# A change to a kernel

A Trainium2 kernel in raw Bass. Each change is traced through the code before it is run; then its result is given, and at the end why.

## The inputs

From the reference program:

~~~python
D_MODEL = 1024
BATCH = 1
SEQ = 512
DEPTH = 1
HEAD_DIM = 64
HEADS_PER_GROUP = 4
DILATED_GROUPS = ((128, 1), (512, 4), (2048, 16))
N_GROUPS = len(DILATED_GROUPS)
N_ATTN_HEADS = N_GROUPS * HEADS_PER_GROUP
ATTN_WIDTH = N_ATTN_HEADS * HEAD_DIM
ATTN_OUT_WIDTH = HEADS_PER_GROUP * HEAD_DIM
ROT_DIM = HEAD_DIM // 4
ROPE_THETA = 500000.0
BLOCK = 128
POOL_WINDOWS = (2, 4, 8, 16)
POOL_GROUP_WIDTH = 128
POOL_WIDTH = len(POOL_WINDOWS) * POOL_GROUP_WIDTH
N_BRANCHES = 2
IN_WIDTH = 3 * ATTN_WIDTH + POOL_WIDTH + N_BRANCHES * D_MODEL
D_FF = 2816
RMS_EPS = 1e-6
DEPTH_2 = 2
CHUNK = 64
N_MIXERS = 2
N_HEADS = 16
HEAD_DIM_2 = D_MODEL // N_HEADS
IDX_HEADS = 8
IDX_DIM = 64
TOPK_MAX = 256
Q_BLOCK = 128
ROPE_THETA_2 = 10000.0
SSM_GROUP = 16
N_GROUPS_2 = D_MODEL // SSM_GROUP
SSM_STATE = 64
CONV_W = 3
EPS = 1e-6
NEG = -1e30
N_ATTN = (DEPTH_2 + 1) // 2
N_SSM = DEPTH_2 // 2
IN_COLS = 3 * D_MODEL + IDX_HEADS * IDX_DIM + IDX_DIM + IDX_HEADS
def setup_inputs(seed=0):
    out = dict(first_inputs(seed))
    for name, value in second_inputs(seed + 1).items():
        if name != "x":
            out[name + "_2"] = value
    return out
def setup_inputs(seed=0):
    import zlib
    import numpy as np
    out = dict(_drawn_inputs(seed))
    spreads = {}
    factors = {'ffn1_norm': 5.332,
     'mix_norm': 5.013,
     'pool_scale': 5.573,
     'ffn2_norm': 6.749,
     'norm_mix_2': 8.0,
     'norm_ffn_2': 6.393,
     'attn_q_gain_2': 8.0,
     'attn_k_gain_2': 8.0,
     'ssm_a_re_2': 64.0,
     'ssm_a_im_2': 35.64,
     'ssm_log_dt_2': 43.32,
     'ssm_b_re_2': 46.888,
     'ssm_b_im_2': 48.896,
     'ssm_c_re_2': 46.64,
     'ssm_c_im_2': 51.92,
     'ffn_conv_b_2': 6.872}
    for name, (base, spread) in spreads.items():
        noise = np.random.default_rng([zlib.crc32(name.encode()), seed]).standard_normal(out[name].shape)
        drawn = base * np.exp(spread * noise) if base else spread * noise
        out[name] = __import__('jax').numpy.asarray(drawn.astype(out[name].dtype))
    for name, factor in factors.items():
        out[name] = (out[name] * factor).astype(out[name].dtype)
    return out
~~~

## The kernel

This version passes the check below. Parts that the changes do not touch are left out, as marked.

~~~python
from contextlib import ExitStack
import numpy as np
import concourse.bass as bass
from concourse import mybir
F32 = mybir.dt.float32
I32 = mybir.dt.int32
ALU = mybir.AluOpType
ACT = mybir.ActivationFunctionType
AX = mybir.AxisListType
P = 128
T = 512
D = 1024
KC = D // P
F = 2816
FC = F // P
NB = T // P
EPS = 1e-6
RING = 4
WCOL = 256
# ... lines 20 to 22 left out
NP = FC // 2
HALF = T // 2
HD = 64
# ... lines 26 to 42 left out
def shape_constants():
# ... lines 44 to 71 left out
    first = band & (kj >= P)
# ... lines 73 to 101 left out
VROWS = {}
VTILES = 6
def vector_rows():
    at = 0
# ... lines 106 to 108 left out
        VROWS[name] = at
# ... lines 110 to 116 left out
def vector_columns(inputs):
# ... lines 118 to 127 left out
    for name in ("attn_q_gain_2", "attn_k_gain_2"):
        gain = np.asarray(inputs[name]).reshape(2, HD // 2)
# ... lines 130 to 139 left out
INNER = ((2, 3, 4), (2, 3, 4), (2, 3), (2, 3))
# ... lines 141 to 186 left out
NORM_OF_FFN = (0, 2, 5, 7)
# ... lines 188 to 252 left out
UNITS = attention_units()
def build(nc, a, out, stop=None):
    ctx = ExitStack()
    with ctx:
        def sb(name, shape, dt=F32):
            return ctx.enter_context(nc.sbuf_tensor(name, shape, dt))
        def sem(name):
            return ctx.enter_context(nc.semaphore(name))
        xT = sb("xT", [P, KC, T])
        hT = sb("hT", [P, KC, T])
        ring = sb("ring", [P, RING, SLOT])
        const = sb("const", [P, NCONST])
        vcol = sb("vcol", [P, VTILES, P])
        mod = sb("mod", [P, 96])
        modg = sb("modg", [P, 32])
        poolw = sb("poolw", [P, 4, P])
# ... lines 269 to 275 stand in the diff
        extra = sb("extra", [P, 3 * P])
        ps = ctx.enter_context(nc.psum_tensor("ps", [P, 8, T], F32))
        def C(name, rows=P):
            lo, hi = CONST[name]
            return const[0:rows, lo:hi]
        def vec(name, k):
            row = VROWS[name] + k
            if name == "ffn_conv_w_2":
# ... lines 284 to 290 stand in the diff
            def __init__(self, start=0):
                self.at = start
            def take(self, n):
                self.at += n
                assert self.at <= 24576, self.at
                return phase[:, self.at - n:self.at]
        gT = phase[:, 0:FC * T]
        cond_row = phase[:, 20480:20480 + D]
        ada_slab = [phase[:, 21504 + j * D:21504 + (j + 1) * D] for j in range(3)]
        u2 = sb("u2", [P, 2, HALF])
        hx = phase[:, FC * T:FC * T + 3 * (KC // 2) * HALF].rearrange("p (s c t) -> p s c t", s=3, c=KC // 2)
        quadrants = [act_t[:, 2 * w:2 * w + 2, :].rearrange("p j t -> p (j t)") for w in range(2)]
        convolved = [[sq[:, 0, :], sq[:, 1, :]], [acc[:, :], rs[:, :]]]
# ... lines 304 to 310 left out
        def inner_pieces(k):
            flat = [phase[:, FC * T - 4 * P:FC * T], poolw[:, :, :].rearrange("p g d -> p (g d)"), masks[:, 0:12 * P]]
            if k < 2:
                flat += [sq[:, :, :].rearrange("p j t -> p (j t)"), acc[:, :], rs[:, :]]
            else:
                flat += [phase[:, RING_TOP:RING_TOP + 16 * P]]
            return [x[:, at:at + 2 * P].rearrange("p (c x) -> p c x", c=2) for x in flat
                    for at in range(0, x.shape[1], 2 * P)]
# ... lines 319 to 327 left out
        def gx(r, s):
            at = FC * T + 3 * (KC // 2) * HALF + 3 * HALF * r if r < 8 else FC * T + 3 * HALF * (r - 8)
            return phase[:, at + HALF * s:at + HALF * (s + 1)]
# ... lines 331 to 360 left out
        w_loaded = [sem(f"w_loaded{i}") for i in range(RING)]
        tile_done = sem("tile_done")
        x_ready = sem("x_ready")
        sq_ready = sem("sq_ready")
        sq_added = sem("sq_added")
        sum_done = sem("sum_done")
        root_done = sem("root_done")
        rinv_done = sem("rinv_done")
        spread_done = sem("spread_done")
        sq2_ready = sem("sq2_ready")
        sq2_added = sem("sq2_added")
        gains2_done = sem("gains2_done")
# ... lines 373 to 424 left out
        quad = sem("quadrant_steps")
# ... lines 426 to 430 left out
        def load_slot(sp, n, src, dst_cols=None):
            if n >= RING:
                sp.wait_ge(tile_done, FREES[n - RING])
            _, c, w = src.shape
            dst = ring[:, n % RING, 0:c * w].rearrange("p (c w) -> p c w", c=c)
            sp.dma_start(dst, src).then_inc(w_loaded[n % RING], 16)
# ... lines 437 to 443 left out
        def strassen_loads(sp, k, wa, wb, wd, b_off, after_first=None, before_down=None):
            n0 = SLOT0[f"ffn{k}"]
            wa, wb, wd = feat(wa), feat(wb), feat(wd)
            for b in range(NP):
                load_slot(sp, n0 + 2 * b, wa[:, :, b * WCOL:(b + 1) * WCOL])
                load_slot(sp, n0 + 2 * b + 1, wb[:, :, b_off + b * WCOL:b_off + (b + 1) * WCOL])
                if b == 1 and after_first is not None:
# ... lines 451 to 459 left out
        def wtile(n, c, chunks, lo, hi):
            width = {KC: WCOL, FC // 2: WCOL}[chunks]
# ... lines 462 to 464 left out
        def down_pe(pe, k, after_half=None):
            n0, e0 = SLOT0[f"ffn{k}"], TILE0[f"ffn{k}"]
            norm, p0 = NORM_OF_FFN[k], FC * k
            nd = n0 + FC
            for q in range(4):
                for s in range(2):
                    slot_wait(pe, nd + 2 * q + s)
                    for t in range(2):
                        m = 2 * q + t
                        if s == 0 and q >= 2:
                            pe.wait_ge(x_ready, KC * norm + m - 3)
# ... lines 476 to 596 left out
        def strassen_up_pe(pe, k):
            n0, e0 = SLOT0[f"ffn{k}"], TILE0[f"ffn{k}"]
            norm, h0 = NORM_OF_FFN[k], h_before(NORM_OF_FFN[k])
# ... lines 600 to 603 left out
            def inner(p, w, name):
# ... lines 605 to 617 left out
                if p == 1 and name in ("P5", "P6", "P7", "P4"):
                    if w == 4:
                        pe.wait_ge(last_mixed, 4 * k + ("P5", "P6", "P4", "P7").index(name) + 1)
                    else:
                        pe.wait_ge(in_mixed, 8 * k + 2 * ("P5", "P6", "P7", "P4").index(name) + 2)
# ... lines 623 to 672 left out
        def strassen_down_pe(pe, k, between=None):
# ... lines 674 to 678 left out
            for q in range(KC // 2):
                bank_of = {name: 4 * (q % 2) + b for name, b in
                           (("P1", 0), ("P2", 0), ("P6", 1), ("P7", 2), ("P4", 2), ("P5", 3), ("P3", 3))}
                for half, names in enumerate((("P1", "P6", "P7", "P5"), ("P2", "P4", "P3"))):
                    for g, (lo, hi) in enumerate(GROUPS):
                        n, last = n0 + 3 * q + g, hi == NP
# ... lines 685 to 727 left out
        def first_step(dve, k, w, step):
# ... lines 729 to 741 left out
            else:
                dst, b = ((c21, bank + 2), (c12, bank + 3))[step - 4]
                ins = dve.tensor_tensor(dst, u, ps[:, b, 0:HALF], ALU.add)
            ins.then_inc(quad, 1)
        def pair_step(dve, k, p, step):
# ... lines 747 to 757 left out
            def add(dst, x, y):
                dve.tensor_tensor(dst, x, y, ALU.add).then_inc(quad, 1)
# ... lines 760 to 842 left out
        def g_mix_last_dve(dve, k):
            last = (4, "P3") if 4 in INNER[k] else (1, "P4")
            dve.wait_ge(tile_done, TILE0[f"ffn{k}"] + EVENTS[k][("up", NP - 1) + last])
# ... lines 846 to 850 left out
        def strassen_silu_act(act, k, after=lambda p: None):
            e0, p0 = TILE0[f"ffn{k}"], FC * k
            def first(p, w):
# ... lines 854 to 895 left out
        def strassen_silu_dve(dve, k, after=lambda p: None):
# ... lines 897 to 907 left out
            for p in range(NP):
# ... lines 909 to 920 left out
                else:
                    for step in range(1, 26):
# ... lines 923 to 925 left out
                        if step in SLAB_BEHIND:
                            ada_slab_dve(dve, k, 4 * p - 2 + SLAB_BEHIND.index(step))
# ... lines 928 to 934 left out
        def strassen_down_act(act, k, after=lambda q: None):
# ... lines 936 to 944 left out
        def strassen_residual_dve(dve, k, factor, add=None):
            e0 = TILE0[f"ffn{k}"]
            u, c22 = u2[:, 0, :], u2[:, 1, :]
            for q in range(KC // 2):
# ... lines 949 to 953 left out
                def quadrant(tile, t, x):
                    dst = xT[:, tile, t * HALF:(t + 1) * HALF]
                    return dve.scalar_tensor_tensor(dst, x, factor(tile), dst, ALU.mult, ALU.add)
# ... lines 957 to 959 left out
                one, two = 2 * q + 1, 2 * q
# ... lines 961 to 965 left out
                quadrant(two, 0, u).then_inc(quad, 1)
                quadrant(one, 1, u).then_inc(quad, 1)
# ... lines 968 to 977 left out
                quadrant(two, 1, c22).then_inc(quad, 1)
                slab(3)
                done("P2")
                quadrant(one, 0, ps[:, bank, 0:HALF]).then_inc(quad, 1)
                done("P4")
                quadrant(two, 0, ps[:, bank + 2, 0:HALF]).then_inc(x_ready, 1)
                if q and add is not None:
                    add(2 * q - 1)
                done("P3")
# ... lines 987 to 992 stand in the diff
            o = nth(n)
            if n:
                act.wait_ge(x_ready, KC * (n - 1) + m + 1)
# ... lines 996 to 1053 stand in the diff
            keep_warm(pe, NORM_BANK + 1, WARM[1])
            pe.wait_ge(rinv_done, RINV[nth(n)])
# ... lines 1056 to 1071 stand in the diff
            def to_order(x):
# ... lines 1073 to 1080 stand in the diff
            if o:
                dve.wait_ge(spread_done, SPREADS[o] - 1)
            spread_dve(dve, rs, "rinv").then_inc(rinv_done, 1)
            dve.wait_ge(spread_done, SPREADS[o])
            for c in range(KC):
                dve.scalar_tensor_tensor(to_order(hT[:, c, :]), from_natural(xT[:, c, :]), gain(c),
                                         from_natural(ps[:, NORM_BANK + 1, :]), ALU.mult, ALU.mult)\
                    .then_inc(signal, 1)
        def square_final(act, m):
            if m == 0:
                act.wait_ge(gated, 2 * FC)
            if m >= 2:
                act.wait_ge(sq2_added, m - 1)
            act.activation(sq2[:, m % 2, :], xT[:, m, :], ACT.Square, scale=vec("final_norm", m))\
                .then_inc(sq2_ready, 1)
        def add_square_final(dve, m):
            dve.wait_ge(sq2_ready, m + 1)
            if m == 0:
                dve.tensor_copy(acc2, sq2[:, 0, :]).then_inc(sq2_added, 1)
            else:
                dve.wait_ge(sq2_added, m)
# ... lines 1102 to 1119 stand in the diff
                at[0] += 1
# ... lines 1121 to 1142 stand in the diff
                                         ALU.mult, ALU.mult).then_inc(h_scaled, 1)
            dve.wait_ge(spread_done, 5)
# ... lines 1145 to 1151 stand in the diff
            for c in range(KC):
                act.wait_ge(h_scaled, first + c + 1)
                act.activation(hT[:, c, :], hT[:, c, :], ACT.Identity, bias=shift(c)).then_inc(h_ready, 1)
                if after is not None:
                    after(c)
        SLABS = 6 * KC
        def cond_load(act, l):
            act.dma_start(cond_row, a["c_2"].to_broadcast([P, D])).then_inc(cond_loaded, 16)
# ... lines 1160 to 1172 left out
        def ada_slab_dve(dve, l, s):
# ... lines 1174 to 1178 left out
            dve.tensor_tensor_reduce(slab, slab, cond, 1.0, vcol[:, 1, at:at + 1], ALU.mult, ALU.add,
                                     mod[:, at:at + 1]).then_inc(ada_step, 1)
        def ada_mod_dve(dve, l):
            dve.wait_ge(ada_step, SLABS * (l + 1))
            for part, name in ((1, "norm_mix_2"), (4, "norm_ffn_2")):
                row = VROWS[name] + KC * l
                dve.scalar_tensor_tensor(modg[:, KC * (2 * l + part // 4):KC * (2 * l + part // 4 + 1)],
                                         mod[:, (6 * l + part) * KC:(6 * l + part + 1) * KC], 1.0,
                                         vcol[:, 0, row:row + KC], ALU.add, ALU.mult).then_inc(mod_done, 1)
# ... lines 1188 to 1193 left out
        def out_combine_pool(pool, at, n, q, steps=range(4)):
# ... lines 1195 to 1210 left out
        def out_mix_dve(dve, at, c, b11, b12, b21, b22, t1, t2, t4, steps=range(4)):
# ... lines 1212 to 1222 left out
        def outputs_pe(pe, at, n0, x0, right, first):
            banks = {"P1": 0, "P2": 0, "P6": 1, "P7": 2, "P4": 2, "P5": 3, "P3": 3}
            for q in range(KC // 2):
                n, i = n0 + q, 28 * at + 7 * q
                for name in ("P1", "P6", "P7", "P5", "P2", "P4", "P3"):
# ... lines 1228 to 1244 left out
                    for c in range(KC // 2):
                        if q == 0 and name == "P1":
                            first(c)
                        elif q == 0:
                            pe.wait_ge(o_mixed, 4 * (KC // 2 * at + c + 1))
                        mm = pe.matmul(ps[:, out_bases(q) + banks[name], 0:HALF], left[:, c], right(name, c),
                                       start=(name in ("P1", "P6", "P7", "P5") and c == 0), stop=(c == KC // 2 - 1),
                                       skip_group_check=True)
# ... lines 1253 to 1264 left out
        def outputs_dve(dve, at, norm, e, factor):
            u, c22 = u2[:, 0, :], u2[:, 1, :]
            for q in range(KC // 2):
                bank, one, two = out_bases(q), 2 * q + 1, 2 * q
                def step(n):
                    return 28 * at + 7 * q + n
                def done(n):
                    dve.wait_ge(tile_done, e + 7 * q + n)
                def quadrant(tile, t, x):
                    dst = xT[:, tile, t * HALF:(t + 1) * HALF]
                    return dve.scalar_tensor_tensor(dst, x, factor(tile), dst, ALU.mult, ALU.add)
# ... lines 1276 to 1279 left out
                quadrant(two, 0, u).then_inc(o_quad, 1)
                quadrant(one, 1, u).then_inc(o_quad, 1)
# ... lines 1282 to 1287 left out
                quadrant(two, 1, c22).then_inc(o_quad, 1)
                done(5)
                quadrant(one, 0, ps[:, bank, 0:HALF]).then_inc(o_quad, 1)
                done(6)
# ... lines 1292 to 1300 stand in the diff
                to, of = part * 32, (part ^ 1) * 32
                act.activation(dst[to:to + 32], src[of:of + 32], ACT.Copy).then_inc(signal, 1)
        e1, n1 = TILE0["mix1"], SLOT0["mix1"]
        E_SLOTS, E_PZ, E_BR, E_OUT1 = 12, 110, 114, 130
# ... lines 1305 to 1328 left out
        def mix1_first_values(pe, c):
# ... lines 1330 to 1333 left out
            for i in range(NB):
# ... lines 1335 to 1340 left out
        def mix1_norm_pe(pe):
# ... lines 1342 to 1344 left out
            mix1_first_values(pe, 2)
            mix1_first_values(pe, 3)
            pe.wait_ge(rinv_done, RINV[1])
            pe.matmul(ps[:, NORM_BANK + 1, :], C("ones"), rs[:, :], start=True, stop=True).then_inc(spread_done, 1)
# ... lines 1349 to 1356 stand in the diff
            dve.wait_ge(spread_done, SPREADS[1] - 1)
            spread_dve(dve, rs, "rinv").then_inc(rinv_done, 1)
            dve.wait_ge(spread_done, SPREADS[1])
            for c in range(KC):
                if c < KC - 1:
                    dve.wait_ge(v_chunks, c + 1)
                else:
                    dve.wait_ge(tile_done, e1 + NB)
                dve.tensor_tensor(hT[:, c, :], hT[:, c, :], ps[:, NORM_BANK + 1, :], ALU.mult).then_inc(h_ready, 1)
        def mix1_pe(pe):
            def gemm(out, n, t, src, chunks=KC, first=None):
                for c in range(chunks):
                    if first is not None:
                        first(c)
                    mm = pe.matmul(out, wtile(n, c, KC, t * P, (t + 1) * P), src(c),
# ... lines 1372 to 1389 left out
            def part(s, name, banks):
# ... lines 1391 to 1405 left out
                for c in range(KC // 2):
                    mm = pe.matmul(ps[:, bank, 0:HALF], left[:, c], right[name](c),
                                   start=(name in ("P1", "P6", "P7", "P5") and c == 0), stop=(c == KC // 2 - 1),
                                   skip_group_check=True)
                mm.then_inc(tile_done, 1)
            for s in range(6):
                base = 4 if s % 2 == 0 else 0
                for name in PRODUCTS:
                    if s == 1 and name in ("P1", "P6", "P7", "P5"):
                        pe.wait_ge(evac1, 9 + PRODUCTS.index(name))
# ... lines 1416 to 1545 left out
        def mix1_act(act):
            act.wait_ge(rinv_done, RINV[1] - 1)
# ... lines 1548 to 1554 left out
            def first(s, bank):
# ... lines 1556 to 1575 left out
            for u in range(NU + 1):
# ... lines 1577 to 1583 left out
                if u < NU:
                    act.wait_ge(s_soft, 3 * u + 3)
                    act.activation(s1[:, u % 2, :], s1[:, u % 2, :], ACT.Exp, scale=HD ** -0.5).then_inc(s_exp, 1)
# ... lines 1587 to 1589 left out
                if u % 2 == 0 and g >= 1:
                    act.wait_ge(m_quad, 5 * (6 + g))
                    one, two = gates[2 * g - 2], gates[2 * g - 1]
                    act.activation(one[:, HALF:], one[:, HALF:], ACT.Exp, scale=-1.0).then_inc(m_gexp, 1)
                    act.activation(two, two, ACT.Exp, scale=-1.0).then_inc(m_gexp, 1)
                if u % 2 == 0 and u < NU:
                    first(6 + g, 0)
                if u % 2 == 1:
                    act.wait_ge(tile_done, e1 + E_SLOTS + 7 * (6 + g) + 5)
                    act.activation(gates[2 * g][:, 0:HALF], ps[:, 0, 0:HALF], ACT.Exp, scale=-1.0).then_inc(m_gexp, 1)
            act.wait_ge(s_strow, 1)
            for k in range(6):
                dst, src = rows[k], ps[0:HPG, 2 + k, :]
                if k >= 2:
                    dst, src = by_residue(dst), natural(src)
                act.activation(dst, src, ACT.Copy).then_inc(s_stc, 1)
            for g in range(G1):
                act.wait_ge(s_w, 3 + g)
                act.activation(rows[2 * g], rows[2 * g], ACT.Exp, scale=HD ** -0.5).then_inc(s_wexp, 1)
# ... lines 1609 to 1611 left out
            for g in range(4):
                act.wait_ge(s_py, g + 1)
                act.activation(hT[:, g, :], ps[:, g % 2, :], ACT.Identity, scale=vec("pool_scale", g)).then_inc(s_pyc, 1)
        def mix1_dve(dve):
# ... lines 1616 to 1676 left out
            def soft(u):
                s, m, _, mask, b = parts(u)
# ... lines 1679 to 1685 left out
                dve.tensor_reduce(m, s, AX.X, ALU.max).then_inc(s_soft, 1)
                dve.wait_ge(s_soft, 3 * u + 2)
                dve.tensor_tensor(s, s, m.unsqueeze(2).to_broadcast([P, b, T // b]), ALU.subtract).then_inc(s_soft, 1)
            def total(u):
                s, _, l, _, _ = parts(u)
                dve.wait_ge(s_exp, u + 1)
                dve.tensor_reduce(l, s, AX.X, ALU.add).then_inc(s_sum, 1)
            def gate(u):
# ... lines 1694 to 1696 left out
                dve.reciprocal(gates[u], gates[u]).then_inc(s_gate, 1)
            for u in range(NU + 2):
# ... lines 1699 to 1707 left out
                if u >= 2 and (u == NU + 1 or (UNITS[u - 2][0], UNITS[u - 2][1] // 2) !=
                               (UNITS[u - 1][0], UNITS[u - 1][1] // 2)):
                    g, h, _ = UNITS[u - 2]
                    o = 3 * (h // 2) + g
                    dve.wait_ge(s_pv, u - 1)
                    dst, src = og1[:, o, :], ps[:, 2 + o % 2, :]
                    if g:
                        dst, src = by_residue(dst), natural(src)
                    dve.tensor_copy(dst, src).then_inc(s_og, 1)
                if u < NU:
                    one, two = gates[u // 2 * 2], gates[u // 2 * 2 + 1]
# ... lines 1719 to 1738 left out
            dve.reciprocal(tot, tot).then_inc(s_w, 1)
# ... lines 1740 to 1754 left out
            for m in range(KC):
# ... lines 1756 to 1758 left out
                dve.tensor_tensor(act_t[:, m % 2, :], ps[:, m % 2, :], gates[KC + m], ALU.mult).then_inc(s_merge, 1)
# ... lines 1760 to 1775 left out
        def mix1_pool(pool):
# ... lines 1777 to 1794 left out
            for g, win in enumerate(POOLS):
                pool.wait_ge(evac1, C_PZ + g + 1)
                cur, lag, k = pool_x[g], 1, 0
                while lag < win:
                    dst = pool_s[k % 2]
# ... lines 1800 to 1804 left out
                mean = pool_s[k % 2]
                pool.tensor_scalar(mean[:, PAD:], cur[:, PAD:], 1.0 / win, 0.0, ALU.mult, ALU.add).then_inc(s_pool, 1)
# ... lines 1807 to 1850 left out
        def tables_act(act):
            act.wait_ge(s_ang, 8)
            act.activation(C("sin"), C("cos"), ACT.Sin, scale=C("half_sign")).then_inc(s_sin, 1)
            act.activation(C("cos"), C("cos"), ACT.Abs).then_inc(s_sin, 1)
            act.wait_ge(s_sin, 2)
            act.activation(C("cos"), C("cos"), ACT.Sin, bias=C("half_pi"), scale=-1.0).then_inc(s_sin, 1)
# ... lines 1857 to 1931 left out
        def mix2_pe(pe):
# ... lines 1933 to 1940 left out
            for t in range(4):
                if t % 2 == 0:
                    slot_wait(pe, n2 + t // 2)
                gemm(ps[:, t, :], n2 + t // 2, t % 2, lambda c: hT[:, c, :],
                     first=(lambda c: pe.wait_ge(h_ready, hn + c + 1)) if t == 0 else None)
# ... lines 1946 to 2385 left out
        GC = 16
# ... lines 2387 to 2390 left out
        CA = [ca_flat[:, n * PAIRS * 5 * GC:(n + 1) * PAIRS * 5 * GC].rearrange("p (j i c) -> p j i c", j=PAIRS, i=5)
# ... lines 2392 to 2394 left out
        CT = [direct_flat[:, n * KC * P:(n + 1) * KC * P].rearrange("p (c s) -> p c s", c=KC) for n in range(2)]
        NPAR = 20
        par = r3.take(NPAR * PAIRS).rearrange("p (k j) -> p k j", k=NPAR)
        DECAY, TURNS = 0, 1
# ... lines 2399 to 2451 left out
        def ssm_loads(sp):
# ... lines 2453 to 2462 left out
            for n, name in enumerate(("ssm_b_re_2", "ssm_b_im_2")):
                src = a[name][0].rearrange("(u g j) s c -> g j s u c", g=2, j=2)
# ... lines 2465 to 2476 left out
        def ssm_place_direct(sp):
            sp.wait_ge(s_drow, 4)
            sp.wait_ge(s_zero, 1)
            for j in range(2):
                for u in range(2):
                    for g in range(2):
                        for l in range(STRIDE):
                            src = 32 * (2 * u + g) + GC * j
# ... lines 2485 to 2499 left out
            def step(ins):
                at[0] += 1
                ins.then_inc(s_small, 1)
                dve.wait_ge(s_small, at[0])
# ... lines 2504 to 2555 left out
        def ssm_narrow(eng, n, signal):
            eng.wait_ge(s_parc, 7)
            src = CT[n].rearrange("p c (v j x) -> p c v j x", v=4, j=2)
            dst = CA[n].rearrange("p (c v) i x -> p c v i x", v=4)
# ... lines 2560 to 2609 left out
        def ssm_turned_act(act, step):
            act.wait_ge(s_par, step + 1)
            if step == 0:
                for n in range(2):
                    for b in range(2):
                        act.activation(CT[n][:, 4 * b:4 * b + 4, :],
                                       ps[:, 4 + 2 * n + b, :].rearrange("p (c s) -> p c s", c=4), ACT.Copy,
                                       scale=1.0 - 2.0 * n).then_inc(s_parc, 1)
            elif step == 1:
                both = ps[:, 4:7, :].rearrange("p b (k x) -> p (b k) x", x=HD)
# ... lines 2620 to 2661 left out
        def ssm_skip_dve(dve):
            dve.tensor_reduce(own_row, C("ident").rearrange("p (b x) -> p x b", x=GC), AX.X, ALU.add).then_inc(s_drow, 1)
            dve.wait_ge(s_drow, 1)
            gain = vcol[:, VROWS["ssm_d_2"] // P, VROWS["ssm_d_2"] % P:VROWS["ssm_d_2"] % P + KC]
            dve.tensor_copy(skip_rows, gain.unsqueeze(2).to_broadcast([P, KC, GC])).then_inc(s_drow, 1)
# ... lines 2667 to 2751 left out
        def ssm_pe(pe):
# ... lines 2753 to 2774 left out
            for c in range(SSM_UNITS + 2):
# ... lines 2776 to 2801 left out
                if c >= 2:
# ... lines 2803 to 2805 left out
                    for n in range(3):
                        for t, half, cols in each():
                            mm = pe.matmul(ps[half, y_bank(v), cols], CA[n // 2][half, 4 * v + t, 1:5, :],
                                           state[v % 2][half, n, t, :], start=False, stop=(n == 2),
                                           skip_group_check=True)
# ... lines 2811 to 2814 left out
            def product(b, w, name):
# ... lines 2816 to 2840 left out
                for c in range(KC // 2):
                    if b == 1 and w == 0 and name in MIXED_OF:
                        pe.wait_ge(o_mixed, 4 * (2 * (KC // 2) + c) + MIXED_OF[name])
                    mm = pe.matmul(ps[:, bank, 0:HALF], left[:, c], glu_right(name, c),
                                   start=(name in ("P1", "P6", "P7", "P5") and c == 0), stop=(c == KC // 2 - 1),
                                   skip_group_check=True)
# ... lines 2847 to 2859 left out
        def nearest(act, u):
# ... lines 2861 to 2863 left out
            for j in range(4):
                act.activation(frac[:, b, j * NK:(j + 1) * NK], steps, ACT.Copy,
                               scale=par[:, TURNS, 4 * u + j:4 * u + j + 1]).then_inc(s_near, 1)
            act.wait_ge(s_near, 6 * u + 4)
            act.activation(near[:, b, :], frac[:, b, :], ACT.Identity, bias=C("magic")[:, 0:1]).then_inc(s_near, 1)
            act.wait_ge(s_near, 6 * u + 5)
            act.activation(near[:, b, :], near[:, b, :], ACT.Identity, bias=C("magic")[:, 1:2]).then_inc(s_near, 1)
        def table(act, u):
# ... lines 2872 to 2876 left out
            act.activation(sinT[u % 3], frac[:, b, :], ACT.Sin, scale=TURN).then_inc(s_tab, 1)
            act.activation(near[:, b, :], frac[:, b, :], ACT.Abs).then_inc(s_tab, 1)
            act.wait_ge(s_tab, 3 * u + 2)
            act.activation(cosT[u % 3], near[:, b, :], ACT.Sin, bias=C("half_pi"), scale=-TURN).then_inc(s_tab, 1)
# ... lines 2881 to 2889 left out
        def ssm_act(act):
# ... lines 2891 to 2906 left out
            def first(b, w):
# ... lines 2908 to 2932 left out
        def ssm_dve(dve):
# ... lines 2934 to 2981 left out
            def quad_step(b, w, step):
# ... lines 2983 to 2994 left out
                else:
                    dst, bank_at = ((c21, bank + 2), (c12, bank + 3))[step - 4]
# ... lines 2997 to 3044 left out
                pool.tensor_scalar(x[:, j * NK:(j + 1) * NK], C("ones"), par[:, DECAY, 4 * u + j:4 * u + j + 1], 0.0,
                                   ALU.mult, ALU.add).then_inc(s_decay, 1)
# ... lines 3047 to 3088 left out
        def out_stores(sp):
            for m in range(KC):
                sp.wait_ge(x_ready, 7 * KC + m + 1)
                sp.dma_start(out[m * P:(m + 1) * P, :], xT[:, m, :]).then_inc(s_out, 16)
            sp.wait_ge(s_out, 16 * KC)
        def positions_load(sp):
            sp.wait_ge(sum_done, 3)
# ... lines 3096 to 3101 left out
        def on(stage):
            return stop is None or stage <= stop
        @block.sync
        def _(sp):
            for m in range(0, KC, 2):
                sp.dma_start(xT[:, m:m + 2, :], feat(a["x"])[:, m:m + 2, :]).then_inc(s_x[m // 2], 16)
            sp.dma_start(const[:, 0:FIRST_CONST], a["shape_constants"][:, 0:FIRST_CONST]).then_inc(s_const, 16)
            sp.dma_start(vcol[:, :, :], a["vectors"]).then_inc(s_vcol, 16)
# ... lines 3110 to 3125 left out
                strassen_loads(sp, 3, up[1], up[1], a["ffn_w_down_2"][1], F)
            if stop is None:
                out_stores(sp)
            if stop is not None:
                sp.wait_ge(x_ready, KC * {0: 1, 1: 2, 2: 3, 3: 5, 4: 6, 5: 7}[stop])
        @block.tensor
        def _(pe):
            pe.wait_ge(s_const, 16)
            norm_pe(pe, 0)
            strassen_up_pe(pe, 0)
            strassen_down_pe(pe, 0)
            mix1_norm_pe(pe)
            if on(1):
                pe.wait_ge(s_late, 32)
# ... lines 3140 to 3160 left out
        def _(act):
# ... lines 3162 to 3165 left out
            def square_and_gain(q):
                for m in range(2 * q, 2 * q + 2):
                    square(act, 1, m)
                    act.activation(hT[:, m, :], xT[:, m, :], ACT.Copy, scale=vec("mix_norm", m)).then_inc(h_scaled, 1)
# ... lines 3170 to 3178 left out
                outputs_act(act, 0, e1 + E_OUT1, lambda m: square(act, 2, m))
                norm_act(act, 2)
            if on(2):
                strassen_silu_act(act, 1, lambda p: tables_act(act) if p == 8 else None)
# ... lines 3183 to 3189 stand in the diff
                shift_act(act, 4, KC, lambda c: shift_of(0, 0, c))
                mix2_act(act)
                outputs_act(act, 1, e2 + E2_OUT, lambda m: square(act, 5, m))
                norm_act(act, 5)
# ... lines 3194 to 3212 left out
                norm_act(act, 7)
                shift_act(act, 7, 4 * KC, lambda c: shift_of(1, 3, c))
            if on(6):
                strassen_conv_act(act, 3)
                strassen_down_act(act, 3)
        @block.vector
        def _(dve):
# ... lines 3220 to 3225 stand in the diff
            strassen_residual_dve(dve, 0, lambda m: 0.5, lambda m: add_square(dve, 1, m))
            mix1_norm_dve(dve)
            if on(1):
                dve.wait_ge(s_late, 32)
                mix1_dve(dve)
                norm_dve(dve, 2, lambda c: vec("ffn2_norm", c))
            if on(2):
# ... lines 3233 to 3240 stand in the diff
                mix2_dve(dve)
                norm_dve(dve, 5, lambda c: modg[:, KC + c:KC + c + 1], shifted=True)
            if on(4):
                h_mix_dve(dve, 2)
# ... lines 3245 to 3257 left out
        def _(pool):
# ... lines 3259 to 3277 left out
def kernel(**inputs):
# ... lines 3279 to 3284 left out
    for name in INPUTS + list(laid_out):
# ... lines 3286 to 3292 left out
        args[name] = nc.dram_tensor(f"in_{name}", x.shape, mybir.dt.from_np(x.dtype), kind="ExternalInput").ap()
    out = nc.dram_tensor("out", (D, T), F32, kind="ExternalOutput").ap()
# ... lines 3295 to 3297 left out
~~~

## The check

Each version is built for the chip and then run in the instruction-level simulator with its race detector on. The run must end, and the outputs must be finite and agree with the reference within bounds. A version can fail by a data race, a semaphore race, a deadlock, NaN or inf, wrong values, a read of memory that it has not written, or a refusal by the build. The simulator fills memory that was never written with NaN and refuses most reads of bytes that still belong to an earlier tile. The race detector takes semaphore waits and drains, with what follows from them, as order. Queue order serves between TensorE's matmuls and transposes, except in the row-tile case below; on another engine it does not order a compute instruction's write after an earlier compute instruction's read, whatever the distance. It also counts as data races, when nothing orders them, two engines on one PSUM bank and 32-partition quadrant, reads included; two matmuls from different row tiles of one tiling mode into one bank and quadrant; and two Pool instructions in which different Q7 cores both read or both write the same 16 partitions, the cores being counted from each operand's start partition. A wait on an engine's compute instruction covers its earlier compute instructions. Most reads of SBUF or PSUM bytes last written under another tensor's name are refused, padding included.

## Change 1, to the kernel above

~~~diff
--- before.py
+++ after.py
@@ -269,7 +269,7 @@
         acc = sb("acc", [P, T])
         sq = sb("sq", [P, 2, T])
         rs = sb("rs", [P, T])
-        norm_small = sb("norm_small", [P, 6 * NB])
+        norm_small = sb("norm_small", [P, 7 * NB])
         gains2 = sb("gains2", [P, KC])
         act_t = sb("act_t", [P, 4, T])
         phase = sb("phase", [P, 24576])
@@ -284,7 +284,7 @@
                 row = VROWS[name] + P * (k // CONV_ROWS) + k % CONV_ROWS
             return vcol[:, row // P, row % P:row % P + 1]
         def small(name):
-            k = ("mean", "root", "rinv", "mean2", "root2", "rinv2").index(name)
+            k = ("both", "root", "rinv", "final_columns", "root2", "rinv2").index(name)
             return norm_small[:, k * NB:(k + 1) * NB]
         sq2, acc2 = act_t[:, 0:2, :], act_t[:, 2, :]
         class Region:
@@ -987,6 +987,8 @@
                 quadrant(one, 1, ps[:, bank + 3, 0:HALF]).then_inc(x_ready, 1)
                 if add is not None:
                     add(2 * q)
+        SUMMED = [KC - 1, KC - 1, KC - 1, KC - 2, KC - 1, KC - 1, KC - 1]
+        ADDED = [sum(SUMMED[:o]) for o in range(8)]
         def nth(n):
             return n if n < 4 else n - 1
         def square(act, n, m):
@@ -996,58 +998,67 @@
             else:
                 act.wait_ge(s_x[m // 2], 16)
             if m >= 2:
-                act.wait_ge(sq_added, (KC - 1) * o + m - 1)
+                act.wait_ge(sq_added, ADDED[o] + m - 1)
             elif o:
-                act.wait_ge(*((sq_added, (KC - 1) * o) if m == 0 else (sum_done, o)))
+                act.wait_ge(sum_done, o)
             act.activation(sq[:, m % 2, :], xT[:, m, :], ACT.Square).then_inc(sq_ready, 1)
         def add_square(dve, n, m):
-            if m == KC - 1:
+            if m >= SUMMED[nth(n)]:
                 return
             o = nth(n)
             dve.wait_ge(sq_ready, KC * o + m + 1)
             if m == 0:
                 if o:
                     dve.wait_ge(sum_done, o)
-                    dve.wait_ge(sq_added, (KC - 1) * o)
+                    dve.wait_ge(sq_added, ADDED[o])
                 dve.tensor_copy(acc[:, :], sq[:, 0, :]).then_inc(sq_added, 1)
             else:
-                dve.wait_ge(sq_added, (KC - 1) * o + m)
+                dve.wait_ge(sq_added, ADDED[o] + m)
                 dve.tensor_tensor(acc[:, :], acc[:, :], sq[:, m % 2, :], ALU.add).then_inc(sq_added, 1)
         def residual_dve(dve, n, tile, bank_of, factor, after=None, squares=True):
             for m in range(KC):
+                if m == KC - 1 and squares:
+                    add_square(dve, n, m - 1)
                 dve.wait_ge(tile_done, tile + m + 1)
                 dve.scalar_tensor_tensor(xT[:, m, :], ps[:, bank_of(m), :], factor(m), xT[:, m, :],
                                          ALU.mult, ALU.add).then_inc(x_ready, 1)
-                if m >= 1 and squares:
+                if 1 <= m < KC - 1 and squares:
                     add_square(dve, n, m - 1)
                 if after is not None and m in after:
                     after[m]()
             if squares:
                 add_square(dve, n, KC - 1)
         WARM_COLS = 128
-        WARM = (0, 3, 3, 1)
+        WARM = (1, 5, 3, 1)
         NORM_BANK = 4
-        def sum_columns(pe, src, at):
+        def sum_columns(pe, src, at, first, last, step=1, moving=None):
+            moving = C("ones")[:, 0:1] if moving is None else moving
+            width = moving.shape[-1]
             for i in range(NB):
-                mm = pe.matmul(ps[:, NORM_BANK, at + i:at + i + 1], src[:, i * P:(i + 1) * P], C("ones")[:, 0:1],
-                               start=True, stop=True)
+                mm = pe.matmul(ps[:, NORM_BANK, at + step * i:at + step * i + width], src[:, i * P:(i + 1) * P], moving,
+                               start=first, stop=last, skip_group_check=True)
             return mm
         def keep_warm(pe, bank, count):
             for _ in range(count):
                 pe.matmul(ps[:, bank, P:P + WARM_COLS], C("ones"), const[:, 0:WARM_COLS], start=True, stop=True)
         def norm_sums_pe(pe, n):
             o = nth(n)
-            pe.wait_ge(sq_added, (KC - 1) * (o + 1))
-            sum_columns(pe, acc, 0)
+            keep_warm(pe, NORM_BANK, WARM[0])
+            pe.wait_ge(sq_added, ADDED[o + 1])
             if n == 3:
-                pe.wait_ge(sq2_added, KC - 1)
-                sum_columns(pe, acc2, 2 * NB)
-            keep_warm(pe, NORM_BANK, WARM[0])
-            pe.wait_ge(sq_ready, KC * (o + 1))
-            mm = sum_columns(pe, sq[:, (KC - 1) % 2, :], NB)
-            if n == 3:
-                pe.wait_ge(sq2_ready, KC)
-                mm = sum_columns(pe, sq2[:, (KC - 1) % 2, :], 3 * NB)
+                columns = small("final_columns")
+                sum_columns(pe, acc, 0, True, False, step=2)
+                pe.wait_ge(sq2_added, KC - 2)
+                sum_columns(pe, acc2, 1, True, False, step=2)
+                pe.wait_ge(sq_ready, KC * o + KC - 1)
+                sum_columns(pe, sq[:, (KC - 2) % 2, :], 0, False, False, step=2, moving=columns[:, 0:2])
+                pe.wait_ge(sq_ready, KC * (o + 1))
+                mm = sum_columns(pe, sq[:, (KC - 1) % 2, :], 0, False, True, step=2, moving=columns[:, 2:4])
+            else:
+                sum_columns(pe, acc, 0, True, False)
+                keep_warm(pe, NORM_BANK, WARM[0])
+                pe.wait_ge(sq_ready, KC * (o + 1))
+                mm = sum_columns(pe, sq[:, (KC - 1) % 2, :], 0, False, True)
             mm.then_inc(sum_done, 1)
         def norm_pe(pe, n):
             norm_sums_pe(pe, n)
@@ -1056,16 +1067,13 @@
             pe.matmul(ps[:, NORM_BANK + 1, :], C("ones"), rs[:, :], start=True, stop=True).then_inc(spread_done, 1)
             keep_warm(pe, NORM_BANK, WARM[2] if n in (5, 6, 7) else WARM[3])
         def norm_act(act, n):
-            act.wait_ge(rinv_done, RINV[nth(n)] - 2)
-            act.activation(small("root"), small("mean"), ACT.Sqrt, bias=C("eps"), scale=1.0 / D)\
+            act.wait_ge(sum_done, nth(n) + 1)
+            act.activation(small("root"), ps[:, NORM_BANK, 0:NB], ACT.Sqrt, bias=C("eps"), scale=1.0 / D)\
                 .then_inc(root_done, 1)
         def spread_dve(dve, dst, x):
             return dve.tensor_tensor(dst[:, :].rearrange("p (i t) -> p i t", i=NB),
                                      C("ident").unsqueeze(1).to_broadcast([P, NB, P]),
                                      small(x).unsqueeze(2).to_broadcast([P, NB, P]), ALU.mult)
-        def total_dve(dve, dst, at):
-            return dve.tensor_reduce(small(dst), ps[:, NORM_BANK, at:at + 2 * NB].rearrange("p (s i) -> p i s", s=2),
-                                     mybir.AxisListType.X, ALU.add)
         def norm_dve(dve, n, gain, shifted=False, by_residue_of_4=False):
             def from_natural(x):
                 return x.rearrange("p (k r) -> p r k", r=STRIDE) if by_residue_of_4 else x
@@ -1073,8 +1081,6 @@
                 return x.rearrange("p (r k) -> p r k", r=STRIDE) if by_residue_of_4 else x
             signal = h_scaled if shifted else h_ready
             o, r = nth(n), RINV[nth(n)]
-            dve.wait_ge(sum_done, o + 1)
-            total_dve(dve, "mean", 0).then_inc(rinv_done, 1)
             dve.wait_ge(root_done, ROOTS[o])
             dve.reciprocal(small("rinv"), small("root")).then_inc(rinv_done, 1)
             dve.wait_ge(rinv_done, r - 1)
@@ -1102,18 +1108,24 @@
                 dve.tensor_tensor(acc2, acc2, sq2[:, m % 2, :], ALU.add).then_inc(sq2_added, 1)
         def norms_pe(pe):
             norm_sums_pe(pe, 3)
-            keep_warm(pe, NORM_BANK + 1, 2 * WARM[1])
-            pe.wait_ge(rinv_done, RINV[3] - 1)
+            keep_warm(pe, NORM_BANK + 1, 7)
+            pe.wait_ge(rinv_done, RINV[3] - 2)
             pe.matmul(ps[:, NORM_BANK + 1, :], C("ones"), rs[:, :], start=True, stop=True).then_inc(spread_done, 1)
             pe.wait_ge(rinv_done, RINV[3])
             pe.matmul(ps[:, NORM_BANK + 3, :], C("ones"), acc[:, :], start=True, stop=True).then_inc(spread_done, 1)
+        def final_columns_dve(dve):
+            row = VROWS["final_norm"] + KC - 2
+            gain, columns = vcol[:, row // P, row % P:row % P + 2], small("final_columns")
+            dve.tensor_copy(columns, C("ones")[:, 0:NB]).then_inc(gains2_done, 1)
+            dve.wait_ge(gains2_done, 1)
+            dve.tensor_tensor(columns.rearrange("p (c s) -> p s c", s=2)[:, 1], gain, gain, ALU.mult)\
+                .then_inc(gains2_done, 1)
         def norms_act(act):
+            act.wait_ge(sum_done, 4)
+            sums = ps[:, NORM_BANK, 0:2 * NB].rearrange("p (i s) -> p s i", s=2)
+            act.activation(small("root"), sums[:, 0], ACT.Sqrt, bias=C("eps"), scale=1.0 / D).then_inc(root_done, 1)
             act.wait_ge(rinv_done, RINV[2] + 2)
-            act.activation(small("root"), small("mean"), ACT.Sqrt, bias=C("eps"), scale=1.0 / D)\
-                .then_inc(root_done, 1)
-            act.wait_ge(rinv_done, RINV[2] + 5)
-            act.activation(small("root2"), small("mean2"), ACT.Sqrt, bias=C("eps"), scale=1.0 / D)\
-                .then_inc(root_done, 1)
+            act.activation(small("root2"), small("both"), ACT.Sqrt, scale=1.0 / D).then_inc(root_done, 1)
         def norms_dve(dve):
             at = [RINV[2]]
             def step(ins):
@@ -1121,22 +1133,18 @@
                 ins.then_inc(rinv_done, 1)
                 dve.wait_ge(rinv_done, at[0])
             dve.wait_ge(sum_done, 4)
-            total_dve(dve, "mean2", 2 * NB).then_inc(rinv_done, 1)
-            total_dve(dve, "mean", 0).then_inc(rinv_done, 1)
-            at[0] += 2
-            dve.wait_ge(root_done, 4)
-            step(dve.reciprocal(small("rinv"), small("root")))
-            step(dve.tensor_tensor(small("mean2"), small("mean2"), small("rinv"), ALU.mult))
-            step(dve.tensor_tensor(small("mean2"), small("mean2"), small("rinv"), ALU.mult))
+            sums = ps[:, NORM_BANK, 0:2 * NB].rearrange("p (i s) -> p s i", s=2)
+            step(dve.tensor_scalar(small("both"), sums[:, 0], EPS, EPS * EPS * D, ALU.mult, ALU.add))
+            step(dve.tensor_tensor(small("both"), small("both"), sums[:, 1], ALU.add))
             dve.tensor_tensor(gains2[:, :], vcol[:, VROWS["final_norm"] // P, VROWS["final_norm"] % P:][:, 0:KC],
                               modg[:, 0:KC], ALU.mult).then_inc(gains2_done, 1)
             dve.wait_ge(root_done, 5)
             step(dve.reciprocal(small("rinv2"), small("root2")))
-            step(dve.tensor_tensor(small("rinv2"), small("rinv2"), small("rinv"), ALU.mult))
             step(spread_dve(dve, rs, "rinv2"))
+            step(dve.reciprocal(small("rinv"), small("root")))
             step(spread_dve(dve, acc, "rinv"))
             assert at[0] == RINV[3]
-            dve.wait_ge(gains2_done, 1)
+            dve.wait_ge(gains2_done, 3)
             dve.wait_ge(spread_done, 4)
             for c in range(KC):
                 dve.scalar_tensor_tensor(hT[:, c, :], xT[:, c, :], gains2[:, c:c + 1], ps[:, NORM_BANK + 1, :],
@@ -1145,7 +1153,7 @@
             for c in range(KC):
                 dve.scalar_tensor_tensor(xT[:, c, :], xT[:, c, :], vec("final_norm", c), ps[:, NORM_BANK + 3, :],
                                          ALU.mult, ALU.mult).then_inc(x_ready, 1)
-        RINV = [3, 6, 9, 18, 21, 24, 27]
+        RINV = [2, 4, 6, 12, 14, 16, 18]
         ROOTS = [1, 2, 3, 5, 6, 7, 8]
         SPREADS = [1, 2, 3, 5, 6, 7, 8]
         def shift_act(act, n, first, shift, after=None):
@@ -1292,9 +1300,12 @@
                 quadrant(two, 0, ps[:, bank + 2, 0:HALF]).then_inc(x_ready, 1)
                 if q:
                     add_square(dve, norm, 2 * q - 1)
+                if one == KC - 1:
+                    add_square(dve, norm, two)
                 done(7)
                 quadrant(one, 1, ps[:, bank + 3, 0:HALF]).then_inc(x_ready, 1)
-                add_square(dve, norm, 2 * q)
+                if one < KC - 1:
+                    add_square(dve, norm, two)
             add_square(dve, norm, KC - 1)
         def swap_halves_act(act, dst, src, signal):
             for part in range(4):
@@ -1349,8 +1360,6 @@
             for c in range(4, KC):
                 mix1_first_values(pe, c)
         def mix1_norm_dve(dve):
-            dve.wait_ge(sum_done, 2)
-            total_dve(dve, "mean", 0).then_inc(rinv_done, 1)
             dve.wait_ge(root_done, ROOTS[1])
             dve.reciprocal(small("rinv"), small("root")).then_inc(rinv_done, 1)
             dve.wait_ge(rinv_done, RINV[1] - 1)
@@ -3183,7 +3192,8 @@
                 def squares(q):
                     for m in range(2 * q, 2 * q + 2):
                         square(act, 3, m)
-                        square_final(act, m)
+                        if m < KC - 2:
+                            square_final(act, m)
                 strassen_down_act(act, 1, squares)
             if on(3):
                 norms_act(act)
@@ -3220,6 +3230,7 @@
             for m in range(KC):
                 add_square(dve, 0, m)
             dve.wait_ge(s_vcol, 16)
+            final_columns_dve(dve)
             norm_dve(dve, 0, lambda c: vec("ffn1_norm", c))
             h_mix_dve(dve, 0)
             strassen_silu_dve(dve, 0)
@@ -3233,8 +3244,9 @@
                 h_mix_dve(dve, 1)
                 strassen_silu_dve(dve, 1, lambda p: tables_dve(dve, p))
                 def add_both(m):
-                    add_square(dve, 3, m)
-                    add_square_final(dve, m)
+                    if m < KC - 2:
+                        add_square(dve, 3, m)
+                        add_square_final(dve, m)
                 strassen_residual_dve(dve, 1, lambda m: 0.5, add_both)
             if on(3):
                 norms_dve(dve)
~~~

### Trace

1. Hunks in order.
- `norm_small` grows to 7*NB; `small` renames "mean" to "both" and "mean2" to "final_columns".
- `SUMMED`, `ADDED` replace the (KC-1) counts on `sq_added`; `square` and `add_square` use them.
- `residual_dve` moves the add of tile 6 ahead of the last `tile_done` wait.
- `WARM` changes; `sum_columns` takes start and stop flags, step and moving operand; `norm_sums_pe` opens with a `keep_warm` into bank 4 and accumulates in PSUM.
- `norm_act` takes the root from PSUM bank 4; `total_dve` goes.
- `norms_pe`, `final_columns_dve`, `norms_act`, `norms_dve` are reworked; `gains2_done` now reaches 3.
- `RINV` shrinks.
- `outputs_dve` moves an add; `mix1_norm_dve` loses a wait and a total.
- `squares`, `add_both` stop at tile 5; the vector block calls `final_columns_dve`.

2. Counts of `sq_added`. `SUMMED` is 7,7,7,6,7,7,7, so `ADDED` is 0,7,14,21,27,34,41,48. For norm 3, tiles 0 to 5 are added, giving 22 to 27. `square(3, 6)` waits 21+5 = 26, the add of tile 4, the last reader of slot 0. `square(3, 7)` waits 27, the add of tile 5, for slot 1. The next norm's first two squares wait `sum_done` 4, which follows PE's reads of both slots. These close.

3. Counts of `rinv_done`. An ordinary norm now increments twice (reciprocal, spread): 2, 4, 6. `norms_dve` starts at 6 and steps six times: both, both, rinv2, rs, rinv, acc, reaching 12 = `RINV[3]`. PE's wait for `RINV[3] - 2` = 10 is the `rs` spread. `norms_act` waits 8, after both writes of "both". The assert holds.

4. Does the root of the final norm match? "both" becomes S*EPS + EPS²*D + S2; divided by D this is m2 + eps*m + eps², and its inverse root is the product of the two former inverses. The algebra holds. DVE reads "root" only after `root_done` 5, which covers 4.

5. `final_columns`: ones in four columns, then columns 1 and 3 overwritten with gain² after `gains2_done` 1. So `columns[:, 0:2]` is (1, g6²) and `columns[:, 2:4]` is (1, g7²). PE reads them after waiting on a later DVE increment of `sq_added`, which covers the earlier writes. The third increment is `gains2`, and `dve.wait_ge(gains2_done, 3)` matches. Written before read, under the same tensor.

6. Moved adds. In `residual_dve`, m = 6 adds tile 5 and m = 7 adds tile 6 first; its `sq_ready` needs only `x_ready` of tile 6, already issued. In `outputs_dve` at q = 3, `one` = 7 and `two` = 6: the add of 6 follows `quadrant(two, 0, ...)`, which carries tile 6's `x_ready` increment. No cycle appears in the printed waits.

7. Who touches bank 4 after `sum_done`? In an ordinary norm only ACT: `act.activation(small("root"), ps[:, NORM_BANK, 0:NB], ...)`. PE next warms `NORM_BANK + 1` and returns to bank 4 after `rinv_done`, which follows the root. That is ordered.

8. The same question for norm 3. ACT: `act.wait_ge(sum_done, 4)`, then an activation on `sums[:, 0]`, a view of `ps[:, NORM_BANK, 0:2 * NB]`. DVE: `dve.wait_ge(sum_done, 4)`, then `step(dve.tensor_scalar(small("both"), sums[:, 0], ...))` and a `tensor_tensor` on `sums[:, 1]`, from the same bank. Does anything order these? ACT waits for `rinv_done` 8 only after issuing its first read. DVE waits for `root_done` 5 only after both of its reads. Neither wait stands between ACT's first read and DVE's two reads. Both engines are released by the same increment and read bank 4, all four quadrants. The Trainium skill's PSUM page says two engines on one bank and quadrant collide, reads against reads included; the check counts that as a data race. The removed version had only DVE read the sums (`total_dve`), with ACT reading SBUF. This is a race on every schedule, and all deciding lines are printed.

9. The opening `keep_warm(pe, NORM_BANK, WARM[0])`, with `WARM[0]` = 1, writes `ps[:, 4, 128:256]` before any wait. In `strassen_down_pe`, q = 3 puts P1 and P2 in bank 4*(3 % 2) + 0 = 4. DVE evacuates it by `quadrant(one, 0, ps[:, bank, 0:HALF])` after `done("P2")`. Formerly the `sq_added` wait came first, and it covered that read. Now no printed line orders PE's write after DVE's read, in a range that overlaps columns 128 to 255. The end of `strassen_down_pe` and the definition of `bank` are left out, so a wait there cannot be excluded. On the printed lines this is a second likely race, also earlier in the kernel, at norm 1 if `mix1_norm_pe` opens with the sums (its first lines are left out).

10. Accumulation flags. `sum_columns(pe, acc, 0, True, False)` issues four matmuls with `start=True` into columns 0, 1, 2, 3 of one bank. By the PSUM page, each start clears the written bits of the whole 2 KiB bank in the quadrants written. After the fourth, only column 3's bits stand. `keep_warm` then starts again in bank 4 at column 128 and clears those too. The following `sum_columns(..., False, True)` therefore finds bits clear and overwrites: the sum is that of tile 7's squares alone, not of all eight tiles. In norm 3, the `acc2` starts clear what `acc` set; the width-2 matmuls at step 2 then overwrite all but column 7 with tile 6's part, and only the last call adds. The root would come from too small a sum: finite, but wrong.

11. Legality: moving operands are fp32 [128, 1] and [128, 2], outputs are 1 or 2 fp32 columns, ACT and DVE read PSUM and write SBUF, and the DVE `tensor_tensor` has one PSUM input. Nothing here is refused. `norm_small` grows by 16 bytes per partition.

12. Weighing. Step 8 is certain from printed lines: ACT and DVE read bank 4 on one release. Step 9 is a likely race earlier in the run. Step 10 gives wrong sums, but those show only when outputs are compared at the end, while the races are met during the run. The forecast is a data race by PSUM bank conflict, with wrong values the second candidate.

Verdict before the run: it fails with a data race (chance of passing: 4 in 100).

### Result

The version failed with a data race.

~~~text
PsumBankConflict: PSUM bank conflict (core 0): PE WRITE(ps) and the earlier DVE READ(ps) both use PSUM bank 4, partitions 0-31, and nothing orders them: the earlier instruction is DVE instruction #494 and engine PE is only synchronized with DVE instructions through #492.
Prior Instruction I-13841 : DVE TensorScalarPtr wait:S[tile_done]>=338 out=[dt.float32@xT_set+3584:[[4096, 128], [1, 256]]] in=[dt.float32@ps_set+2048:[[4096, 128], [1, 256]], 0.5, dt.float32@xT_set+3584:[[4096, 128], [1, 256]]] op0=AluOpType.mult reverse0=False op1=AluOpType.add reverse1=False apply_transpose=False is_tensor_scalar_addr=False is_scalar_tensor_tensor=True is_tensor_tensor_scan=False negate_second_output=False  update:S[quadrant_steps]++1
Current Instruction I-2313 :  PE Matmult out=[dt.float32@ps_set+2176:[[4096, 128], [1, 128]]] in=[dt.float32@const_set:[[3144, 128], [1, 128]], dt.float32@const_set+128:[[3144, 128], [1, 128]]] start_tensor_calc=True stop_tensor_calc=True tile_size=(128, 128) tile_position=(0, 0) 
~~~

## Trying a fix

Step 9 found it: the PE write at `ps_set+2176`, columns 128 to 255 of bank 4, is the opening `keep_warm`; DVE #494 reads `ps_set+2048` under `tile_done` 338, and PE is ordered only through #492. Steps 8 and 10 hold too, and are mended.

~~~diff
--- before.py
+++ after.py
@@ -1037,18 +1037,19 @@
             for i in range(NB):
                 mm = pe.matmul(ps[:, NORM_BANK, at + step * i:at + step * i + width], src[:, i * P:(i + 1) * P], moving,
-                               start=first, stop=last, skip_group_check=True)
+                               start=first and i == 0, stop=last, skip_group_check=True)
             return mm
-        def keep_warm(pe, bank, count):
+        def keep_warm(pe, bank, count, first=True):
             for _ in range(count):
-                pe.matmul(ps[:, bank, P:P + WARM_COLS], C("ones"), const[:, 0:WARM_COLS], start=True, stop=True)
+                pe.matmul(ps[:, bank, P:P + WARM_COLS], C("ones"), const[:, 0:WARM_COLS], start=first, stop=True,
+                          skip_group_check=True)
         def norm_sums_pe(pe, n):
             o = nth(n)
+            pe.wait_ge(sq_added, ADDED[o + 1])
             keep_warm(pe, NORM_BANK, WARM[0])
-            pe.wait_ge(sq_added, ADDED[o + 1])
             if n == 3:
                 columns = small("final_columns")
                 sum_columns(pe, acc, 0, True, False, step=2)
                 pe.wait_ge(sq2_added, KC - 2)
-                sum_columns(pe, acc2, 1, True, False, step=2)
+                sum_columns(pe, acc2, 1, False, False, step=2)
                 pe.wait_ge(sq_ready, KC * o + KC - 1)
                 sum_columns(pe, sq[:, (KC - 2) % 2, :], 0, False, False, step=2, moving=columns[:, 0:2])
@@ -1057,5 +1058,5 @@
             else:
                 sum_columns(pe, acc, 0, True, False)
-                keep_warm(pe, NORM_BANK, WARM[0])
+                keep_warm(pe, NORM_BANK, WARM[0], False)
                 pe.wait_ge(sq_ready, KC * (o + 1))
                 mm = sum_columns(pe, sq[:, (KC - 1) % 2, :], 0, False, True)
@@ -1133,5 +1134,5 @@
                 ins.then_inc(rinv_done, 1)
                 dve.wait_ge(rinv_done, at[0])
-            dve.wait_ge(sum_done, 4)
+            dve.wait_ge(root_done, 4)
             sums = ps[:, NORM_BANK, 0:2 * NB].rearrange("p (i s) -> p s i", s=2)
             step(dve.tensor_scalar(small("both"), sums[:, 0], EPS, EPS * EPS * D, ALU.mult, ALU.add))
~~~

The last counted add follows the P2 read on DVE, so `sq_added` orders the warm write. `root_done` 4 places DVE's reads after ACT's, without a cycle. One start per group now clears bank 4, so the other columns overwrite once and then accumulate; the middle warm keeps their bits. The moved adds release PE before tile 7 is read, so a left-out bank map could still collide. No count changes; a pass is likely. Chance of passing: 80 in 100.

The patched version passed the check.

The run confirms the patched version as a whole, which was not run on a chip; no hunk was tested alone. The patch cures the fault. It gives up the part of the change that put the opening `keep_warm` before the `sq_added` wait, and in norm 3 DVE's first reads of the sums now follow ACT's root. The forecast's left-out bank map did not collide in this run.

## Why change 1 failed

The rule is the check's and the Trainium skill's PSUM page: two engines may not be on one bank and quadrant at once. Before the change, `norm_sums_pe` waited on `sq_added` ahead of its first write to bank 4. A chip is at risk too: where the accesses overlap the page reports a collision error and wrong reads, and the matmul may overwrite columns 128 to 255 before DVE has read them.

The trace in hindsight. The forecast of a data race was right. Step 9 holds the reported pair, and the result settles its doubt: no left-out wait orders it. Step 12 gave the greater weight to step 8, a different pair that this run did not report. Step 1 is wrong in one detail: `squares` still calls `square(act, 3, m)` for tiles 6 and 7, and only its `square_final` stops at tile 5, as step 2 in effect assumes. The "only" of step 6 is too strong: by `act.wait_ge(sq_added, ADDED[o] + m - 1)` the square of tile 6 also waits for the add of tile 4, but DVE issues that add earlier, so no cycle follows. The patched version also mends the lines of steps 8 and 10; failure by either alone was not run.

To carry over. When a PSUM access, a warming matmul included, is moved ahead of a semaphore wait, find the last access, read or write, that each other engine makes to the same bank and quadrants, and check that the order that remains covers it.
